# A change to a kernel

A Trainium2 kernel in raw Bass. Each change is traced through the code before it is run; then its result is given, and at the end why.

## The inputs

From the reference program:

~~~python
D_MODEL = 1024
BATCH = 1
SEQ = 256
DEPTH = 2
POOL_WINDOWS = (2, 4, 8, 16)
POOL_WIDTH = 512
POOL_GROUP = POOL_WIDTH // len(POOL_WINDOWS)
N_HEADS = 8
HEAD_DIM = 64
ATTN_WIDTH = N_HEADS * HEAD_DIM
MOBA_BLOCK = 256
MOBA_TOP_K = 3
Q_CHUNK = 64
ROPE_THETA = 10000.0
N_BRANCH = 2
IN_WIDTH = POOL_WIDTH + 3 * ATTN_WIDTH + N_BRANCH * D_MODEL
D_FF = 2816
EPS = 1e-6
NEG = -1e30
GRID_W = 64
NA_HEADS = 8
NA_HEAD_DIM = 64
NA_WIN_ROWS = 8
NA_WIN_COLS = 16
NA_W = NA_HEADS * NA_HEAD_DIM
RET_HEADS = 4
RET_QK_DIM = 128
RET_V_DIM = 256
RET_CHUNK = 128
RET_QK_W = RET_HEADS * RET_QK_DIM
RET_V_W = RET_HEADS * RET_V_DIM
ROPE_BASE = 10000.0
IN_SIZES = (NA_W, NA_W, NA_W, RET_QK_W, RET_QK_W, RET_V_W, RET_V_W, D_MODEL, D_MODEL)
IN_SPLITS = tuple(int(s) for s in np.cumsum(IN_SIZES)[:-1])
D_IN = int(sum(IN_SIZES))
CONV_W = 3
PLE_DIM = 256
LN_EPS = 1e-5
GN_EPS = 1e-6
DEEPNORM_ALPHA = (2.0 * DEPTH) ** 0.25
DEEPNORM_BETA = (8.0 * DEPTH) ** -0.25
def setup_inputs(seed=0):
    out = dict(first_inputs(seed))
    for name, value in second_inputs(seed + 1).items():
        if name != "x":
            out[name + "_2"] = value
    return out
def setup_inputs(seed=0):
    import zlib
    import numpy as np
    out = dict(_drawn_inputs(seed))
    spreads = {}
    factors = {'q_norm': 4.513,
     'k_norm': 4.336,
     'na_rpb_2': 59.161,
     'ret_decay_f_2': 24.512,
     'ret_decay_b_2': 24.624,
     'w_branch_a_2': 2.713,
     'conv_b_2': 8.0}
    for name, (base, spread) in spreads.items():
        noise = np.random.default_rng([zlib.crc32(name.encode()), seed]).standard_normal(out[name].shape)
        drawn = base * np.exp(spread * noise) if base else spread * noise
        out[name] = __import__('jax').numpy.asarray(drawn.astype(out[name].dtype))
    for name, factor in factors.items():
        out[name] = (out[name] * factor).astype(out[name].dtype)
    return out
~~~

## The kernel

This version passes the check below. Parts that the changes do not touch are left out, as marked.

~~~python
from contextlib import ExitStack
import numpy as np
import concourse.bass as bass
from concourse import mybir
F32 = mybir.dt.float32
F32R = mybir.dt.float32r
ACT = mybir.ActivationFunctionType
ALU = mybir.AluOpType
P = 128
T = 256
D = 1024
DT = D // P
TT = T // P
DEPTH = 2
# ... lines 15 to 17 left out
HALVES = HEADS // 2
WINDOWS = (2, 4, 8, 16)
POOL_EDGE = max(WINDOWS)
# ... lines 21 to 26 left out
ALPHA = (2.0 * DEPTH) ** 0.25
# ... lines 28 to 35 left out
MIX1 = 24
MIX2 = 42
# ... lines 38 to 44 stand in the diff
C_G1, C_B1, C_G2, C_B2, C_TAP, C_CONVB = 0, 8, 16, 24, 32, 32 + 3 * FT
C_LF = C_CONVB + FT
C_LB = C_LF + RET_HEADS
COLS2 = C_LB + RET_HEADS
K_IDENT, K_MEAN, K_HEAD = 0, P, 2 * P
# ... lines 50 to 57 left out
    def __init__(self, sem, hybrid, second=0, setup=0, between=0):
        self.sem = sem
        self.per = (hybrid, second)
        self.before = (setup, setup + DEPTH * hybrid + between)
class Place:
    def __init__(self, kind, layer):
        self.kind, self.layer = kind, layer
    def at(self, signal, n):
        return self.layer * signal.per[self.kind] + (signal.before[self.kind] + n)
# ... lines 67 to 69 left out
    for n, (kind, i) in enumerate((("A", 0), ("B", 0), ("A", 1), ("B", 1), ("D", 0))):
        step(kind, i, c0 + n, 0)
    with eng.Fori(0, PAIRS - 3) as turn:
        for n, (kind, lag) in enumerate((("A", 0), ("B", 0), ("D", 1))):
            step(kind, turn + (2 - lag), c0 + 5 + n, turn)
    for n, (kind, lag) in enumerate((("A", 0), ("B", 0), ("D", 1))):
        step(kind, PAIRS - 1 - lag, c0 + FFN_CHUNKS - 4 + n, 0)
    step("D", PAIRS - 1, c0 + FFN_CHUNKS - 1, 0)
def hybrid_and_neighbourhood_kernel(nc, xT, stream, cols1, cols2, pool_w, pT, rpb, consts, out):
    ctx = ExitStack()
    with ctx:
        def sb(name, shape, dt=F32):
            return ctx.enter_context(nc.sbuf_tensor(name, shape, dt))
        def sem(name):
            return ctx.enter_context(nc.semaphore(name))
        def signal(name, hybrid, second=0, setup=0, between=0):
            return Signal(sem(name), hybrid, second, setup, between)
# ... lines 87 to 90 left out
        in_parts = sb("in_parts", [P, 2, DT, T], F32R)
        in_hi, in_lo = in_parts[:, 0, :, :], in_parts[:, 1, :, :]
        att_hi = sb("att_hi", [P, HALVES, T], F32R)
        att_lo = sb("att_lo", [P, HALVES, T], F32R)
        br_parts = sb("br_parts", [P, 2, DT, T], F32R)
        br_hi, br_lo = br_parts[:, 0, :, :], br_parts[:, 1, :, :]
        hid_hi = sb("hid_hi", [P, 2, T], F32R)
        hid_lo = sb("hid_lo", [P, 2, T], F32R)
        ple_hi = sb("ple_hi", [P, 2, T], F32R)
        ple_lo = sb("ple_lo", [P, 2, T], F32R)
# ... lines 101 to 108 stand in the diff
        floor = sb("floor", [P, TT])
        k_floor = sb("k_floor", [P, TT])
        factor = sb("factor", [P, T])
        qk_var = sb("qk_var", [P, TT, 2 * HEADS])
        qk_rs = sb("qk_rs", [P, TT, 2 * HEADS])
        k_cols = sb("k_cols", [P, TT, 2 * P])
        stat = sb("stat", [P, 2, 8])
        group = sb("group", [P, 2, TT, 12])
        soft = sb("soft", [P, 2, TT, T])
        softT = sb("softT", [P, 2, TT, T])
# ... lines 119 to 125 left out
        area5 = sb("area5", [P, DT, T])
        work = area0
# ... lines 128 to 139 left out
        pool_both = area5[:, 0:4, :].rearrange("p a t -> p (a t)")
        pool_cur = area5[:, 4:6, :].rearrange("p a t -> p (a t)")
# ... lines 142 to 146 left out
        ple_out = area3
        ple_gate = area1
# ... lines 149 to 155 stand in the diff
        up_two = ctx.enter_context(nc.psum_tensor("up_two", [P, 2, 2, T], F32))
        banks += [gate_two[:, 0, :, :], gate_two[:, 1, :, :], up_two[:, 0, :, :], up_two[:, 1, :, :]]
# ... lines 158 to 169 left out
        mean_of = konst[:, K_MEAN:K_MEAN + P]
# ... lines 171 to 175 left out
        earlier = konst[:, K_DIST + TT * T:K_DIST + 2 * TT * T]
# ... lines 177 to 189 left out
        small_set = sem("small_set")
# ... lines 191 to 219 left out
        acc_done = signal("acc_done", 2 * (HALVES - 1), HALVES - 1)
# ... lines 221 to 246 left out
        merged_lo = signal("merged_lo", 4, 4)
# ... lines 248 to 277 left out
        ret_ready = signal("ret_ready", 0, RET_HEADS)
        ple_split_hi = signal("ple_split_hi", 0, 1)
# ... lines 280 to 290 stand in the diff
        ln_rstd = signal("ln_rstd", 0, 2)
        ln_scaled = signal("ln_scaled", 0, 2 * DT)
# ... lines 293 to 318 left out
        def _(pool):
            pool.memset(softT[:, 0, 0, :], 0.0).then_inc(warm_set, 1)
            pool.memset(eps6, EPS).then_inc(small_set, 1)
            pool.memset(eps5, LN_EPS).then_inc(small_set, 1)
            pool.memset(minus_half, -0.5).then_inc(small_set, 1)
# ... lines 324 to 329 stand in the diff
                                          if len(base.shape) > 2 else minus_half.broadcast_to([P, TT]), ALU.pow)
            def rest(out, whole, upper):
                return pool.tensor_tensor(out, whole, upper.bitcast(F32), ALU.subtract)
# ... lines 333 to 339 stand in the diff
                here = Place(0, layer)
                norm(here, 0)
# ... lines 342 to 351 left out
                for k in range(len(WINDOWS)):
# ... lines 353 to 356 left out
                    pool.tensor_tensor(sums[k % 2][:, k:4, back:T], src[:, k:4, back:T], src[:, k:4, 0:T - back],
                                       ALU.add).then_inc(pool_step.sem, 1)
# ... lines 359 to 361 left out
                for b in range(2):
                    first = sums[b][:, b:4:2, 0:POOL_EDGE]
                    pool.tensor_tensor(first, first, edge[:, b:4:2, :], ALU.mult).then_inc(pool_step.sem, 1)
                pool.wait_ge(pool_step.sem, here.at(pool_step, 10))
                for g in range(len(WINDOWS)):
                    pool.tensor_tensor(sums[g % 2][:, g, :], sums[g % 2][:, g, :],
                                       small[:, 3 + g:4 + g].broadcast_to([P, T]), ALU.mult).then_inc(pool_step.sem, 1)
# ... lines 369 to 373 left out
            def load_tables(l, n):
# ... lines 375 to 380 left out
                pool.tensor_tensor(rows, rows, masks, ALU.add).then_inc(bias_ready.sem, 1)
            pool.wait_ge(pool_y.sem, DEPTH)
            load_tables(0, 1)
            for layer in range(DEPTH):
# ... lines 385 to 388 left out
                for h in range(RET_HEADS):
                    pool.tensor_tensor(decays[:, h, :], later, cur[:, C_LF + h:C_LF + h + 1].broadcast_to([P, TT * T]),
                                       ALU.mult).then_inc(dist_step.sem, 1)
                    pool.tensor_tensor(backward[:, h, :], earlier, cur[:, C_LB + h:C_LB + h + 1].broadcast_to([P, TT * T]),
                                       ALU.mult).then_inc(dist_step.sem, 1)
# ... lines 394 to 408 left out
                rest(ple_lo[:, :, :], ple_in[:, :, :], ple_hi[:, :, :]).then_inc(ple_split.sem, 1)
# ... lines 410 to 416 left out
        def _(act):
# ... lines 418 to 420 left out
            def chunk_done(here, c, turn=0):
                act.wait_ge(w_used[c % SLOTS], here.uses(c, turn) + 1)
            def split_after(here, c, turn=0):
                split_hi(c % SLOTS, here.uses(c, turn) + 1)
# ... lines 425 to 484 left out
            def turn_halves(here, n, two):
# ... lines 486 to 488 left out
                for at in range(0, P, half):
                    other = at + half if at // half % 2 == 0 else at - half
                    act.dma_start(place[at:at + half], two[other:other + half]).then_inc(qk_turned[n % 2].sem, 16)
# ... lines 492 to 511 left out
            act.wait_ge(small_set, SMALL)
# ... lines 513 to 520 left out
            for layer in range(DEPTH):
# ... lines 522 to 527 left out
                for m in range(MIX1):
# ... lines 529 to 531 left out
                    if m < 4:
# ... lines 533 to 537 left out
                        act.activation(qk_sq[:, m % 2, :], flat(bank[:, :, :]), ACT.Square).then_inc(qk_sq_ready.sem, 1)
# ... lines 539 to 610 left out
            for layer in range(DEPTH):
# ... lines 612 to 617 left out
                def shifted_upper(n, col_b):
                    for k in range(DT):
                        act.wait_ge(ln_scaled.sem, here.at(ln_scaled, DT * n + k + 1))
                        act.activation(br_hi[:, k, :], work[:, k, :], ACT.Identity,
                                       bias=cur[:, col_b + k:col_b + k + 1]).then_inc(xs_hi.sem, 1)
                def shifted(n, col_b):
                    for k in range(DT):
# ... lines 625 to 637 stand in the diff
                        act.wait_ge(x_new.sem, here.at(x_new, 0))
                    bank = banks[4 + m % 2 if m < 38 else m - 34]
# ... lines 640 to 645 left out
                    elif m < 10:
                        two = ret_qk[:, 2 * (m - 6):2 * (m - 5), :]
                        act.activation(two, bank[:, :, :], ACT.Copy).then_inc(mix_evac.sem, 1)
# ... lines 649 to 682 left out
                    if 0 <= m - 18 < RET_HEADS:
                        h = m - 18
                        split_after(here, m)
# ... lines 686 to 688 left out
                    if m == 24:
                        act.wait_ge(ple_in_sem, (layer + 1) * 16)
                        act.activation(ple_hi[:, :, :], ple_in[:, :, :], ACT.Copy).then_inc(ple_split_hi.sem, 1)
                    if 28 <= m < 31:
                        split_after(here, m)
                        merged_upper(here, merged2, br_hi, m - 28)
# ... lines 695 to 703 stand in the diff
                            e = act.activation(ple_out[:, 2 * a:2 * a + 2, :], banks[4 + a][:, :, :], ACT.Copy)
                        e.then_inc(mix_evac.sem, 1)
                        variance(0)
                        shifted_upper(0, C_B1)
                    elif m == 37:
                        split_after(here, m)
# ... lines 710 to 712 left out
                        shifted(0, C_B1)
                    elif not 0 <= m - 18 < RET_HEADS:
                        split_after(here, m)
                def step(kind, i, c, turn):
# ... lines 717 to 719 left out
                    if kind == "A":
                        lower_half(up_gate, gate_two).then_inc(gate_part.sem, 1)
                        act.wait_ge(gate_sum.sem, here.at(gate_sum, i + 1))
                        for a in range(2):
                            mid = cur[:, bass.ds(i * 2 + (C_TAP + FT + a), 1)]
                            add = cur[:, bass.ds(i * 2 + (C_CONVB + a), 1)]
                            e = act.activation(glu_a[:, a, :], up_gate[:, a, :], ACT.Identity, bias=add, scale=mid)
                        e.then_inc(gate_act.sem, 1)
                    if kind == "B":
# ... lines 729 to 736 left out
                        for a in range(2):
                            mid = cur[:, bass.ds(i * 2 + (C_TAP + FT + FT // 2 + a), 1)]
                            add = cur[:, bass.ds(i * 2 + (C_CONVB + FT // 2 + a), 1)]
# ... lines 740 to 745 left out
                        if c == CHUNKS[1] - 3:
                            if layer < DEPTH - 1:
                                split_after(here, c, turn)
# ... lines 749 to 753 left out
                    elif c == CHUNKS[1] - 2:
                        if layer < DEPTH - 1:
                            chunk_done(here, c, turn)
                            split_after(here, c, turn)
# ... lines 758 to 764 stand in the diff
                shifted(1, C_B2)
        @block.vector
        def _(dve):
            def split_lo(s, uses):
                dve.wait_ge(hi_ready[s], uses + 1)
                dve.tensor_tensor(w_lo[:, s, :], raw[:, s, :], w_hi[:, s, :].bitcast(F32), ALU.subtract
                                  ).then_inc(lo_ready[s], 1)
            def chunk_done(here, c, turn=0):
                dve.wait_ge(w_used[c % SLOTS], here.uses(c, turn) + 1)
            def split_after(here, c, turn=0):
                split_lo(c % SLOTS, here.uses(c, turn) + 1)
# ... lines 776 to 783 left out
            def sum_squares(here, n):
                first = squares_of[n][:, 0:2, :]
                for j in range(1, HALVES):
# ... lines 787 to 789 left out
                    dve.tensor_tensor(first, first, squares_of[n][:, 2 * j:2 * j + 2, :], ALU.add).then_inc(sq_sum.sem, 1)
            def norm_factor(here, n):
                dve.wait_ge(rstd_ready.sem, here.at(rstd_ready, n + 1))
                dve.tensor_copy(factor[:, :], rstd_norms[n]).then_inc(factor_ready.sem, 1)
                dve.wait_ge(factor_ready.sem, here.at(factor_ready, n + 1))
            def merged_lower(here, j, merged, upper, lower):
                dve.wait_ge(merged_hi.sem, here.at(merged_hi, j + 1))
                rest(lower[:, 2 * j:2 * j + 2, :], merged[:, 2 * j:2 * j + 2, :], upper[:, 2 * j:2 * j + 2, :]
                     ).then_inc(merged_lo.sem, 1)
# ... lines 799 to 804 left out
            def ffn(here, c0, f, n_next, next_gains):
                final = c0 + FFN_CHUNKS - 1
                def scaled_gate(i):
                    dve.wait_ge(gate_sum.sem, here.at(gate_sum, i + (f * PAIRS + 1)))
                    dve.tensor_tensor(glu_a, glu_a, factors, ALU.mult).then_inc(gate_scaled.sem, 1)
                def scaled_up(i):
                    dve.wait_ge(up_sum.sem, here.at(up_sum, i + (f * PAIRS + 1)))
                    dve.tensor_tensor(glu_b, glu_b, factors, ALU.mult).then_inc(up_scaled.sem, 1)
                def product(i):
                    dve.wait_ge(up_scaled.sem, here.at(up_scaled, i + (f * PAIRS + 1)))
                    dve.wait_ge(gate_act.sem, here.at(gate_act, i + (f * PAIRS + 1)))
                    dve.tensor_tensor(hidden, glu_a, glu_b, ALU.mult).then_inc(prod_ready.sem, 1)
                def step(kind, i, c, turn):
# ... lines 818 to 846 left out
                    elif c == final:
                        for j in range(HALVES):
                            if j < HALVES - 1:
                                dve.wait_ge(acc_done.sem, here.at(acc_done, f * (HALVES - 1) + j + 1))
                            else:
                                chunk_done(here, c)
                            two = x[:, 2 * j:2 * j + 2, :]
                            dve.scalar_tensor_tensor(out=two, in0=banks[j][:, :, :], scalar=0.5, in1=two, op0=ALU.mult,
                                                     op1=ALU.add).then_inc(x_ready.sem, 1)
# ... lines 856 to 889 left out
            def turn_pairs(here, n, two, cos, sin):
# ... lines 891 to 893 left out
                dve.tensor_tensor(turned, turned, table(sin), ALU.mult).then_inc(qk_sin.sem, 1)
                dve.tensor_tensor(two, two, table(cos), ALU.mult).then_inc(qk_cos.sem, 1)
                dve.wait_ge(qk_sin.sem, here.at(qk_sin, n + 1))
                dve.wait_ge(qk_cos.sem, here.at(qk_cos, n + 1))
                dve.tensor_tensor(two, two, turned, ALU.add).then_inc(qk_ready.sem, 1)
# ... lines 899 to 912 left out
            for layer in range(DEPTH):
# ... lines 914 to 916 left out
                for m in range(MIX1):
# ... lines 918 to 926 left out
                    if 6 <= m < 16:
                        branch, j = (m - 8) // HALVES, (m - 8) % HALVES
                        out = u[:, 2 * (m - 6):2 * (m - 5), :] if m < 8 else gates1[branch][:, 2 * j:2 * j + 2, :]
                        dve.tensor_tensor(out, banks[4 + m % 2][:, :, :], factors, ALU.mult).then_inc(mix_scaled.sem, 1)
# ... lines 931 to 935 left out
                    if 3 <= m < 7:
                        p = m - 3
                        two = qk[:, 2 * p:2 * p + 2, :]
                        turn_pairs(here, p, two, K_COS1, K_SIN1)
                        if p >= 2:
                            dve.wait_ge(qk_ready.sem, here.at(qk_ready, p + 1))
                            dve.wait_ge(k_spread.sem, here.at(k_spread, p - 1))
                            dve.tensor_tensor(two, two, banks[p][:, :, :], ALU.mult).then_inc(k_normed.sem, 1)
# ... lines 944 to 980 left out
                    if m >= 20:
                        j = m - 20
                        two = x[:, 2 * j:2 * j + 2, :]
                        dve.tensor_tensor(two, two, banks[j][:, :, :], ALU.add).then_inc(x_ready.sem, 1)
# ... lines 985 to 996 left out
            dve.tensor_tensor(last[:, :, 0:RET_HEADS], steps[3][:, :, 0:RET_HEADS], steps[2][:, :, 0:RET_HEADS],
                              ALU.subtract).then_inc(decay_step, 1)
            dve.tensor_tensor(last[:, :, RET_HEADS:], steps[2][:, :, RET_HEADS:], steps[3][:, :, RET_HEADS:],
                              ALU.subtract).then_inc(decay_step, 1)
            dve.wait_ge(decay_step, 3)
            for layer in range(DEPTH):
# ... lines 1003 to 1020 stand in the diff
                        dve.scalar_tensor_tensor(out=br_lo[:, k, :], in0=work[:, k, :],
                                                 scalar=cur[:, col_b + k:col_b + k + 1],
                                                 in1=br_hi[:, k, :].bitcast(F32), op0=ALU.add, op1=ALU.subtract
# ... lines 1024 to 1029 stand in the diff
                        if lower and k >= 3:
                            shifted_lower(k - 3)
                    if lower:
                        for k in range(DT - 3, DT):
                            shifted_lower(k)
                for m in range(MIX2):
                    chunk_done(here, m)
# ... lines 1037 to 1054 left out
                    if 0 <= m - 18 < RET_HEADS:
# ... lines 1056 to 1058 left out
                        dve.tensor_tensor(gated, gated, banks[6][:, :, :], ALU.mult).then_inc(ret_y.sem, 1)
# ... lines 1060 to 1088 left out
                    if 28 <= m < 32:
# ... lines 1090 to 1093 left out
                        dve.tensor_tensor(part, part, banks[j % 2][:, :, :], ALU.mult).then_inc(branch_evac.sem, 1)
                        dve.wait_ge(branch_evac.sem, here.at(branch_evac, 3 + j))
                        dve.tensor_tensor(merged2[:, f:f + 2, :], merged2[:, f:f + 2, :], part, ALU.add
                                          ).then_inc(merged_ready.sem, 1)
                        if j >= 1:
# ... lines 1099 to 1110 stand in the diff
                        dve.wait_ge(mix_evac.sem, here.at(mix_evac, 29 + j))
                        dve.tensor_tensor(flat(two), flat(two), ple_gate[:, j % 2, :], ALU.mult).then_inc(ple_mul.sem, 1)
                        dve.wait_ge(ple_mul.sem, here.at(ple_mul, j + 1))
                        dve.scalar_tensor_tensor(out=x[:, 2 * j:2 * j + 2, :], in0=x[:, 2 * j:2 * j + 2, :], scalar=ALPHA,
                                                 in1=two, op0=ALU.mult, op1=ALU.add).then_inc(base_ready.sem, 1)
                    if m >= 8 and m % 2 == 0 and (m - 8) // 2 < HALVES:
                        attention_lower(here, (m - 8) // 2)
# ... lines 1118 to 1128 stand in the diff
                    for a in range(2):
                        w = cur[:, bass.ds(i * 2 + (first + a), 1)]
                        e = dve.scalar_tensor_tensor(out=out[:, a, 1:T], in0=bank[:, a, 0:T - 1], scalar=w,
                                                     in1=out[:, a, 1:T], op0=ALU.mult, op1=ALU.add)
                    e.then_inc(left.sem, 1)
                    dve.wait_ge(left.sem, here.at(left, n))
                    for a in range(2):
                        w = cur[:, bass.ds(i * 2 + (first + 2 * FT + a), 1)]
# ... lines 1137 to 1139 left out
                def step(kind, i, c, turn):
# ... lines 1141 to 1149 left out
                    if kind == "B":
# ... lines 1151 to 1163 left out
                        dve.tensor_tensor(hidden, glu_a, glu_b, ALU.mult).then_inc(prod_ready.sem, 1)
# ... lines 1165 to 1169 left out
                        hidden_lower(here, i + 1)
                    if c < CHUNKS[1] - 3 or c == CHUNKS[1] - 3 and layer < DEPTH - 1:
# ... lines 1172 to 1188 stand in the diff
                layer_norm(1, C_G2, C_B2, layer < DEPTH - 1)
        @block.tensor
        def _(pe):
            def take(here, c, turn=0):
                pe.wait_ge(lo_ready[c % SLOTS], here.uses(c, turn) + 1)
            def product(out, whi, wlo, xhi, xlo, start, stop):
                pe.matmul(out, whi, xlo, start=start, stop=False, skip_group_check=True)
                pe.matmul(out, wlo, xhi, start=False, stop=False, skip_group_check=True)
                return pe.matmul(out, whi, xhi, start=False, stop=stop, skip_group_check=True)
            def features(c, outs, hi, lo, tiles, k_first=None, fresh=True, stop=True, tile_done=None):
                s, width = c % SLOTS, len(outs) * P
                def one(f, k):
                    at = k * width + f * P
                    return product(outs[f], w_hi[:, s, at:at + P], w_lo[:, s, at:at + P], hi[:, k, :], lo[:, k, :],
                                   start=fresh and k == 0 and f % 2 == 0, stop=stop and k == tiles - 1)
                if k_first is not None:
                    for k in range(tiles):
                        k_first(k)
                        for f in range(len(outs)):
                            e = one(f, k)
                else:
                    for f in range(len(outs)):
                        for k in range(tiles):
                            e = one(f, k)
                        if tile_done and f < len(outs) - 1:
                            tile_done(f, e)
                return e.then_inc(w_used[s], 1)
            def halves(c, pair, parts, k_first=lambda k: None):
                s = c % SLOTS
                for k in range(DT):
                    k_first(k)
                    for f in range(2):
                        at = k * 2 * P + f * P
                        pe.matmul(pair[:, f, :, :], w_hi[:, s, at:at + P], parts[:, :, k, :], start=k == 0, stop=False,
                                  skip_group_check=True)
# ... lines 1224 to 1226 left out
            def two(bank):
# ... lines 1228 to 1237 left out
            def square_mean(here, n):
# ... lines 1239 to 1241 left out
                for a in range(TT):
                    for f in range(2):
                        e = pe.matmul(means[n][:, a:a + 1], squares_of[n][:, f, a * P:(a + 1) * P], mean_of[:, 0:1],
                                      start=f == 0, stop=f == 1, skip_group_check=True)
                e.then_inc(ss_ready.sem, 1)
            def spread(out, cols):
                for a in range(TT):
                    e = pe.matmul(out[:, a * P:(a + 1) * P], cols(a), ident, start=True, stop=True, skip_group_check=True)
# ... lines 1250 to 1255 stand in the diff
                    for k in range(2):
                        at = k * D + t * P
                        e = product(acc[t], w_hi[:, s, at:at + P], w_lo[:, s, at:at + P], att_hi[:, k, :],
# ... lines 1259 to 1264 stand in the diff
                        take(here, c, turn)
                    if kind == "D":
# ... lines 1267 to 1269 left out
                        else:
                            features(c, acc, hid_hi, hid_lo, 2, fresh=c == c0 + 4, stop=False)
# ... lines 1272 to 1303 left out
            def weigh_values(here, j, keys):
# ... lines 1305 to 1308 left out
                for k in range(TT):
                    n = P * sum(k * P < keys[a] for a in range(TT))
                    for half in range(2):
                        rows = slice(HEAD_DIM * half, HEAD_DIM * (half + 1))
                        h = 2 * j + half
                        e = pe.matmul(banks[7][rows, j % 2, T - n:T], v_tok[:, k, h * HEAD_DIM:(h + 1) * HEAD_DIM],
                                      flat(softT[:, half, :, :])[:, at:at + n], start=k == 0, stop=k == TT - 1,
                                      skip_group_check=True)
# ... lines 1317 to 1322 left out
            for layer in range(DEPTH):
# ... lines 1324 to 1328 left out
                def norm_start(n, c0):
# ... lines 1330 to 1340 left out
                    def start(c):
                        k_first = unscaled(n) if c == c0 else spread_at if c == c0 + 2 else None
                        if layer == 0 and n == 0 and c < 2:
                            k_first = first_pieces(c)
# ... lines 1345 to 1358 left out
                for m in range(MIX1):
# ... lines 1360 to 1377 left out
                    elif 16 <= m < 20:
                        at = (0, 2, 4, 2)[m - 16]
                        outs = two(banks[at]) + two(banks[at + 1])
                        hi, lo = (in_hi, in_lo) if m < 18 else (att_hi, att_lo)
                        features(c, outs, hi, lo, HALVES, tile_done=second_half if m == 19 else None)
                    elif m == 20:
                        features(c, two(banks[m - 20]), in_hi, in_lo, DT, k_first=lambda k: pe.wait_ge(
                            merged_lo.sem, here.at(merged_lo, k // 2 + 1)))
# ... lines 1386 to 1406 left out
                    if m == 10:
                        pe.wait_ge(pool_d.sem, here.at(pool_d, 4))
                        pe.wait_ge(pool_w_ready.sem, here.at(pool_w_ready, 1))
                        for g in range(4):
                            e = pe.matmul(banks[g // 2][:, g % 2, :], pool_cur[:, g * P:(g + 1) * P], sums[g % 2][:, g, :],
                                          start=True, stop=True, skip_group_check=True)
# ... lines 1413 to 1418 left out
                        pe.wait_ge(k_normed.sem, here.at(k_normed, 2))
                        scores(here, (m - 7) // 2, CAUSAL_KEYS)
# ... lines 1421 to 1440 stand in the diff
                    spread_factor(rstd_ln).then_inc(ln_rstd.sem, 1)
                def settled(n):
# ... lines 1443 to 1447 left out
                for m in range(MIX2):
# ... lines 1449 to 1468 left out
                    if m == 0:
                        features(m, two(bank), br_hi, br_lo, DT, k_first=settled(-1))
                    elif m in (4, 5) or 10 <= m < 14:
                        tokens(m, bank, br_hi, br_lo)
                    elif m in (22, 23):
# ... lines 1474 to 1476 left out
                        features(m, two(banks[at]) + two(banks[at + 1]), att_hi, att_lo, HALVES)
                    elif 28 <= m < 32:
# ... lines 1479 to 1492 stand in the diff
                    elif m == 38:
                        features(m, two(bank), br_hi, br_lo, DT, k_first=settled(0))
                    else:
                        features(m, two(bank), br_hi, br_lo, DT)
# ... lines 1497 to 1512 left out
                    if 0 <= m - 16 < RET_HEADS:
# ... lines 1514 to 1517 left out
                        for a in range(TT):
                            for k in range(TT):
                                e = pe.matmul(banks[h % 2][:, a, :], softT[:, h % 2, k, a * P:(a + 1) * P],
                                              ret_v[:, k, h * RET_V:(h + 1) * RET_V], start=k == 0, stop=k == TT - 1,
                                              skip_group_check=True)
# ... lines 1523 to 1532 left out
                def up_start(c):
                    if c < MIX2 + 2:
                        pe.wait_ge(mix_evac.sem, here.at(mix_evac, 30 if c == MIX2 else 32))
# ... lines 1536 to 1542 stand in the diff
def _constants():
    f32 = np.float32
# ... lines 1545 to 1582 left out
        at = i * T + (D_FF if kind == "B" else 0)
# ... lines 1584 to 1588 left out
def _columns(w, n, first=0):
# ... lines 1590 to 1654 left out
~~~

## The check

Each version is built for the chip and then run in the instruction-level simulator with its race detector on. The run must end, and the outputs must be finite and agree with the reference within bounds. A version can fail by a data race, a semaphore race, a deadlock, NaN or inf, wrong values, a read of memory that it has not written, or a refusal by the build. The simulator fills memory that was never written with NaN and refuses most reads of bytes that still belong to an earlier tile.

## Change 1, to the kernel above

~~~diff
--- before.py
+++ after.py
@@ -38,7 +38,7 @@
 CHUNKS = (2 * FFN_CHUNKS + MIX1, MIX2 + FFN_CHUNKS)
 USES = tuple(c // SLOTS for c in CHUNKS)
 STREAM = DEPTH * sum(CHUNKS)
-SMALL = 4 + len(WINDOWS)
+SMALL = 5 + len(WINDOWS)
 C_FFN1, C_MIX, C_FFN2, C_GATE, C_SCALE, C_Q, C_K = 0, 8, 16, 24, 40, 44, 45
 COLS1 = 46
 FT = 2 * D_FF // P
@@ -101,8 +101,9 @@
         konst = sb("konst", [P, CONSTS])
         col1 = sb("col1", [P, DEPTH + 1, COLS1])
         col2 = sb("col2", [P, DEPTH, COLS2])
-        small = sb("small", [P, 8])
+        small = sb("small", [P, 9])
         eps6, eps5, minus_half, floor0 = small[:, 0:1], small[:, 1:2], small[:, 2:3], small[:, 7:8]
+        minus_part = small[:, 8:9]
         decay = sb("decay", [P, 4, DEPTH * 2 * RET_HEADS])
         ms = sb("ms", [P, TT])
         rs = sb("rs", [P, TT])
@@ -149,7 +150,8 @@
         up_other = area1[:, 0, :].rearrange("p (a t) -> p a t", a=2)
         turned_places = ((softT[:, 0, :, :], softT[:, 1, :, :]), (ret_turn, ret_turn2[:, :, :]))
         backward = area3[:, :, :].rearrange("p (h m) t -> p h (m t)", h=RET_HEADS)
-        z_pairs = area5[:, 0:2, :]
+        c_sums = area5[:, 0:2, :]
+        offset_sq = factor
         decays = area5[:, :, :].rearrange("p (h m) t -> p h (m t)", h=RET_HEADS)
         banks = [ctx.enter_context(nc.psum_tensor(f"bank{b}", [P, 2, T], F32)) for b in range(4)]
         gate_two = ctx.enter_context(nc.psum_tensor("gate_two", [P, 2, 2, T], F32))
@@ -280,11 +282,19 @@
         ple_split = signal("ple_split", 0, 1)
         ple_mul = signal("ple_mul", 0, 4)
         base_ready = signal("base_ready", 0, 4)
-        z_ready = signal("z_ready", 0, 2 * HALVES)
-        z_sum = signal("z_sum", 0, 4)
-        mu_ready = signal("mu_ready", 0, 2)
+        first_done = signal("first_done", 0, 1)
+        z_ready = signal("z_ready", 0, 4)
+        shift_ready = signal("shift_ready", 0, 2)
+        x_shifted = signal("x_shifted", 0, 2 * (HALVES - 1))
         c_ready = signal("c_ready", 0, 2 * HALVES)
         c_sq = signal("c_sq", 0, 2 * HALVES)
+        c_sum1 = signal("c_sum1", 0, 2)
+        c_sum2 = signal("c_sum2", 0, 2)
+        csq_sum1 = signal("csq_sum1", 0, 2)
+        csq_sum2 = signal("csq_sum2", 0, 4)
+        offset_ready = signal("offset_ready", 0, 2)
+        offset_squared = signal("offset_squared", 0, 2)
+        centred = signal("centred", 0, 2 * HALVES)
         var_ready = signal("var_ready", 0, 2)
         ln_var = signal("ln_var", 0, 2)
         ln_rs = signal("ln_rs", 0, 2)
@@ -324,6 +334,7 @@
             for g, w in enumerate(WINDOWS):
                 pool.memset(small[:, 3 + g:4 + g], 1.0 / w).then_inc(small_set, 1)
             pool.memset(floor0, HEAD_DIM * EPS * EPS).then_inc(small_set, 1)
+            pool.memset(minus_part, -1.0 / P).then_inc(small_set, 1)
             pool.wait_ge(small_set, SMALL)
             def power(out, base):
                 return pool.tensor_tensor(out, base, minus_half.unsqueeze(1).broadcast_to([P, *base.shape[1:]])
@@ -333,7 +344,13 @@
             def norm(here, n):
                 pool.wait_ge(ms_ready.sem, here.at(ms_ready, n + 1))
                 power(rs[:, :], ms[:, :]).then_inc(rs_ready.sem, 1)
+            def first_sums(here, n):
+                pool.wait_ge(c_ready.sem, here.at(c_ready, HALVES * n + 2))
+                pool.tensor_tensor(c_sums, x[:, 0:2, :], x[:, 2:4, :], ALU.add).then_inc(c_sum1.sem, 1)
+                pool.wait_ge(c_sq.sem, here.at(c_sq, HALVES * n + 2))
+                pool.tensor_tensor(work[:, 0:2, :], work[:, 0:2, :], work[:, 2:4, :], ALU.add).then_inc(csq_sum1.sem, 1)
             def layer_norm(here, n):
+                first_sums(here, n)
                 pool.wait_ge(ln_var.sem, here.at(ln_var, n + 1))
                 power(rs[:, :], ms[:, :]).then_inc(ln_rs.sem, 1)
             for layer in range(DEPTH):
@@ -625,13 +642,16 @@
                         act.wait_ge(ln_scaled.sem, here.at(ln_scaled, DT * n + k + 1))
                         act.activation(x[:, k, :], work[:, k, :], ACT.Identity, bias=cur[:, col_b + k:col_b + k + 1]
                                        ).then_inc(x_new.sem, 1)
-                def centred_squares(n):
+                def shifted_squares(n, pairs):
                     if n == 1:
                         act.wait_ge(x_new.sem, here.at(x_new, DT))
-                    for j in range(HALVES):
+                    for j in pairs:
                         act.wait_ge(c_ready.sem, here.at(c_ready, HALVES * n + j + 1))
                         act.activation(work[:, 2 * j:2 * j + 2, :], x[:, 2 * j:2 * j + 2, :], ACT.Square
                                        ).then_inc(c_sq.sem, 1)
+                def offset_square(n):
+                    act.wait_ge(offset_ready.sem, here.at(offset_ready, n + 1))
+                    act.activation(offset_sq[:, :], banks[6][:, 1, :], ACT.Square).then_inc(offset_squared.sem, 1)
                 for m in range(MIX2):
                     chunk_done(here, m)
                     if m == 0 and layer:
@@ -695,9 +715,16 @@
                     elif m == 31:
                         merged_upper(here, merged2, br_hi, m - 28)
                         split_after(here, m)
-                    elif m == 35:
+                    elif m == 33:
                         split_after(here, m)
-                        centred_squares(0)
+                        shifted_squares(0, (0, 1))
+                    elif m in (34, 35):
+                        if m == 34:
+                            split_after(here, m)
+                        shifted_squares(0, (m - 32,))
+                        if m == 35:
+                            split_after(here, m)
+                            offset_square(0)
                     elif m == 36:
                         split_after(here, m)
                         for a in range(2):
@@ -758,7 +785,8 @@
                     elif not final:
                         split_after(here, c, turn)
                 ffn_walk(act, MIX2, step)
-                centred_squares(1)
+                shifted_squares(1, range(HALVES))
+                offset_square(1)
                 variance(1)
                 if layer < DEPTH - 1:
                     shifted_upper(1, C_B2)
@@ -1003,18 +1031,48 @@
                 here = Place(1, layer)
                 cur = col2[:, layer, :]
                 split_lo(2, here.uses(2))
-                def centred(n):
-                    dve.wait_ge(mu_ready.sem, here.at(mu_ready, n + 1))
-                    mu = banks[6][:, 0:1, :].broadcast_to([P, 2, T])
+                away = banks[6][:, 0:1, :].broadcast_to([P, 2, T])
+                def first_tile(n, k):
+                    if n == 0:
+                        e = dve.scalar_tensor_tensor(out=x[:, k, :], in0=x[:, k, :], scalar=ALPHA, in1=banks[0][:, k, :],
+                                                     op0=ALU.mult, op1=ALU.add)
+                    else:
+                        e = dve.tensor_tensor(x[:, k, :], x[:, k, :], banks[0][:, k, :], ALU.add)
+                    e.then_inc(z_ready.sem, 1)
+                def first_shifted(n):
+                    dve.wait_ge(shift_ready.sem, here.at(shift_ready, n + 1))
+                    dve.wait_ge(z_ready.sem, here.at(z_ready, 2 * n + 2))
+                    dve.tensor_tensor(x[:, 0:2, :], x[:, 0:2, :], away, ALU.add).then_inc(c_ready.sem, 1)
+                def input_shifted(n, j):
+                    two = x[:, 2 * j:2 * j + 2, :]
+                    if n == 0:
+                        e = dve.scalar_tensor_tensor(out=two, in0=two, scalar=ALPHA, in1=away, op0=ALU.mult, op1=ALU.add)
+                    else:
+                        e = dve.tensor_tensor(two, two, away, ALU.add)
+                    e.then_inc(x_shifted.sem, 1)
+                def pair_shifted(n, j):
+                    two = x[:, 2 * j:2 * j + 2, :]
+                    dve.wait_ge(x_shifted.sem, here.at(x_shifted, (HALVES - 1) * n + j))
+                    dve.tensor_tensor(two, two, banks[j][:, :, :], ALU.add).then_inc(c_ready.sem, 1)
+                def shifted_sum(n):
+                    dve.wait_ge(c_sum1.sem, here.at(c_sum1, n + 1))
+                    dve.wait_ge(c_ready.sem, here.at(c_ready, HALVES * n + 3))
+                    dve.tensor_tensor(c_sums, c_sums, x[:, 4:6, :], ALU.add).then_inc(c_sum2.sem, 1)
+                def square_sums(n):
+                    first = work[:, 0:2, :]
+                    for j in (2, 3):
+                        if j == 2:
+                            dve.wait_ge(csq_sum1.sem, here.at(csq_sum1, n + 1))
+                        else:
+                            dve.wait_ge(csq_sum2.sem, here.at(csq_sum2, 2 * n + 1))
+                        dve.wait_ge(c_sq.sem, here.at(c_sq, HALVES * n + j + 1))
+                        dve.tensor_tensor(first, first, work[:, 2 * j:2 * j + 2, :], ALU.add).then_inc(csq_sum2.sem, 1)
+                def centre(n):
+                    offset = banks[6][:, 1:2, :].broadcast_to([P, 2, T])
+                    dve.wait_ge(offset_ready.sem, here.at(offset_ready, n + 1))
                     for j in range(HALVES):
                         two = x[:, 2 * j:2 * j + 2, :]
-                        dve.tensor_tensor(two, two, mu, ALU.subtract).then_inc(c_ready.sem, 1)
-                def pair_sum(n, j):
-                    dve.wait_ge(z_ready.sem, here.at(z_ready, HALVES * n + j + 1))
-                    if j == 2:
-                        dve.wait_ge(z_sum.sem, here.at(z_sum, 2 * n + 1))
-                    dve.tensor_tensor(z_pairs, x[:, 0:2, :] if j == 1 else z_pairs, x[:, 2 * j:2 * j + 2, :], ALU.add
-                                      ).then_inc(z_sum.sem, 1)
+                        dve.tensor_tensor(two, two, offset, ALU.subtract).then_inc(centred.sem, 1)
                 def layer_norm(n, col, col_b, lower=True):
                     def shifted_lower(k):
                         dve.wait_ge(xs_hi.sem, here.at(xs_hi, DT * n + k + 1))
@@ -1024,6 +1082,8 @@
                                                  ).then_inc(xs_ready.sem, 1)
                     dve.wait_ge(ln_rstd.sem, here.at(ln_rstd, n + 1))
                     for k in range(DT):
+                        if k % 2 == 0:
+                            dve.wait_ge(centred.sem, here.at(centred, HALVES * n + k // 2 + 1))
                         dve.scalar_tensor_tensor(out=work[:, k, :], in0=x[:, k, :], scalar=cur[:, col + k:col + k + 1],
                                                  in1=rstd_ln, op0=ALU.mult, op1=ALU.mult
                                                  ).then_inc(ln_scaled.sem, 1)
@@ -1099,12 +1159,20 @@
                             merged_lower(here, j - 1, merged2, br_hi, br_lo)
                         if j == HALVES - 1:
                             merged_lower(here, j, merged2, br_hi, br_lo)
-                    if 32 <= m < 36:
-                        two = x[:, 2 * (m - 32):2 * (m - 31), :]
-                        dve.scalar_tensor_tensor(out=two, in0=two, scalar=ALPHA, in1=banks[m - 32][:, :, :], op0=ALU.mult,
-                                                 op1=ALU.add).then_inc(z_ready.sem, 1)
-                        if m in (33, 34):
-                            pair_sum(0, m - 32)
+                    if m == 32:
+                        for k in range(2):
+                            first_tile(0, k)
+                    elif m == 33:
+                        first_shifted(0)
+                        for j in range(1, HALVES):
+                            input_shifted(0, j)
+                        pair_shifted(0, 1)
+                    elif m == 34:
+                        pair_shifted(0, 2)
+                        shifted_sum(0)
+                    elif m == 35:
+                        pair_shifted(0, 3)
+                        square_sums(0)
                     if m >= 38:
                         j = m - 38
                         two = ple_out[:, 2 * j:2 * j + 2, :]
@@ -1118,11 +1186,11 @@
                     if 0 <= m - 5 < HEADS:
                         softmax_weights(here, m - 5, ALL_KEYS)
                     if m == 35:
-                        centred(0)
+                        centre(0)
                         split_after(here, m)
                     elif m == 36:
+                        layer_norm(0, C_G1, C_B1)
                         split_after(here, m)
-                        layer_norm(0, C_G1, C_B1)
                     elif not 0 <= m - 16 < RET_HEADS:
                         split_after(here, m)
                 def taps(out, bank, i, first, left, done, n):
@@ -1172,17 +1240,24 @@
                         split_after(here, c, turn)
                     elif final:
                         dve.wait_ge(base_ready.sem, here.at(base_ready, 4))
-                        for j in range(HALVES):
-                            if j < HALVES - 1:
-                                dve.wait_ge(acc_done.sem, here.at(acc_done, j + 1))
-                            else:
-                                chunk_done(here, c)
-                            two = x[:, 2 * j:2 * j + 2, :]
-                            dve.tensor_tensor(two, two, banks[j][:, :, :], ALU.add).then_inc(z_ready.sem, 1)
-                            if j in (1, 2):
-                                pair_sum(1, j)
+                        dve.wait_ge(first_done.sem, here.at(first_done, 1))
+                        first_tile(1, 0)
+                        dve.wait_ge(acc_done.sem, here.at(acc_done, 1))
+                        first_tile(1, 1)
+                        first_shifted(1)
+                        input_shifted(1, 1)
+                        input_shifted(1, 2)
+                        dve.wait_ge(acc_done.sem, here.at(acc_done, 2))
+                        pair_shifted(1, 1)
+                        input_shifted(1, 3)
+                        dve.wait_ge(acc_done.sem, here.at(acc_done, 3))
+                        pair_shifted(1, 2)
+                        shifted_sum(1)
+                        chunk_done(here, c)
+                        pair_shifted(1, 3)
+                        square_sums(1)
                 ffn_walk(dve, MIX2, step)
-                centred(1)
+                centre(1)
                 if layer < DEPTH - 1:
                     chunk_done(here, CHUNKS[1] - 2)
                     split_after(here, CHUNKS[1] - 2)
@@ -1250,6 +1325,10 @@
                 return e
             def spread_factor(out):
                 return spread(out, lambda a: rs[:, a:a + 1].broadcast_to([P, P]))
+            def shift(here, n):
+                pe.wait_ge(z_ready.sem, here.at(z_ready, 2 * n + 1))
+                pe.matmul(banks[6][:, 0, :], minus_part.broadcast_to([P, P]), x[:, 0, :], start=True, stop=True
+                          ).then_inc(shift_ready.sem, 1)
             def ffn_final(here, c, f):
                 s = c % SLOTS
                 for t in range(DT):
@@ -1259,6 +1338,11 @@
                                     att_lo[:, k, :], start=False, stop=k == 1)
                     if t % 2:
                         e.then_inc(acc_done.sem if t < DT - 1 else w_used[s], 1)
+                    if here.kind == 1:
+                        if t == 0:
+                            e.then_inc(first_done.sem, 1)
+                        elif t == 1:
+                            shift(here, 1)
             def ffn(here, c0, f, start, parts):
                 def step(kind, i, c, turn):
                     if not (here.kind == 0 and here.layer == 0 and f == 0 and c in (0, 1)):
@@ -1421,20 +1505,26 @@
                 ffn(here, FFN_CHUNKS + MIX1, 1, norm_start(2, FFN_CHUNKS + MIX1), br_parts)
             for layer in range(DEPTH):
                 here = Place(1, layer)
-                def mean(n):
-                    pe.wait_ge(z_sum.sem, here.at(z_sum, 2 * n + 2))
+                def offset(n):
+                    pe.wait_ge(c_sum2.sem, here.at(c_sum2, n + 1))
                     for f in range(2):
-                        pe.matmul(banks[6][:, 0, :], mean_of, z_pairs[:, f, :], start=f == 0, stop=False)
-                    pe.wait_ge(z_ready.sem, here.at(z_ready, HALVES * (n + 1)))
-                    for f in (DT - 2, DT - 1):
-                        e = pe.matmul(banks[6][:, 0, :], mean_of, x[:, f, :], start=False, stop=f == DT - 1)
-                    e.then_inc(mu_ready.sem, 1)
+                        pe.matmul(banks[6][:, 1, :], mean_of, c_sums[:, f, :], start=f == 0, stop=False,
+                                  skip_group_check=True)
+                    pe.wait_ge(c_ready.sem, here.at(c_ready, HALVES * (n + 1)))
+                    for f in range(2):
+                        e = pe.matmul(banks[6][:, 1, :], mean_of, x[:, DT - 2 + f, :], start=False, stop=f == 1,
+                                      skip_group_check=True)
+                    e.then_inc(offset_ready.sem, 1)
                 def variance(n):
-                    for f in range(DT):
-                        pe.wait_ge(c_sq.sem, here.at(c_sq, HALVES * n + f // 2 + 1))
+                    pe.wait_ge(csq_sum2.sem, here.at(csq_sum2, 2 * n + 2))
+                    for f in range(2):
                         for a in range(TT):
-                            e = pe.matmul(banks[7][:, 0, a:a + 1], work[:, f, a * P:(a + 1) * P], mean_of[:, 0:1],
-                                          start=f == 0 and a == 0, stop=f == DT - 1, skip_group_check=True)
+                            pe.matmul(banks[7][:, 0, a:a + 1], work[:, f, a * P:(a + 1) * P], mean_of[:, 0:1],
+                                      start=f == 0 and a == 0, stop=False, skip_group_check=True)
+                    pe.wait_ge(offset_squared.sem, here.at(offset_squared, n + 1))
+                    for a in range(TT):
+                        e = pe.matmul(banks[7][:, 0, a:a + 1], offset_sq[:, a * P:(a + 1) * P], minus_part,
+                                      start=False, stop=True, skip_group_check=True)
                     e.then_inc(var_ready.sem, 1)
                 def ln_factor(n):
                     pe.wait_ge(ln_rs.sem, here.at(ln_rs, n + 1))
@@ -1479,14 +1569,13 @@
                         features(m, two(banks[m % 2]), in_hi, in_lo, DT)
                     elif 32 <= m < 36:
                         features(m, two(banks[m - 32]), br_hi, br_lo, DT, k_first=None if m > 32 else lambda k: pe.wait_ge(
-                            merged_lo.sem, here.at(merged_lo, k // 2 + 1)))
-                        if m == 35:
-                            mean(0)
+                            merged_lo.sem, here.at(merged_lo, k // 2 + 1)),
+                                 tile_done=(lambda f, e: shift(here, 0)) if m == 33 else None)
                     elif m in (36, 37):
                         at = 4 if m == 36 else 2
                         outs = two(banks[at]) + two(banks[at + 1])
                         if m == 36:
-                            features(m, outs, ple_hi, ple_lo, 2)
+                            features(m, outs, ple_hi, ple_lo, 2, k_first=lambda k: offset(0) if k == 1 else None)
                             variance(0)
                         else:
                             features(m, outs, ple_hi, ple_lo, 2, k_first=lambda k: ln_factor(0) if k == 1 else None)
@@ -1536,7 +1625,7 @@
                         halves(c, gate_two if c == MIX2 else up_two, br_parts)
                     return c < MIX2 + 2
                 ffn(here, MIX2, 0, up_start, br_parts)
-                mean(1)
+                offset(1)
                 variance(1)
                 ln_factor(1)
     return nc
~~~

### Trace

1. Hunks in order.
- `SMALL` becomes 9; `small` becomes [P, 9], `minus_part` is column 8, with a new Pool memset.
- `z_pairs` is renamed `c_sums` (area5[:, 0:2]); `offset_sq` aliases `factor`.
- `z_ready` goes from 8 to 4 per layer; `z_sum` and `mu_ready` go; ten signals are added.
- Pool `first_sums` writes `c_sums` and `work[:, 0:2]`.
- ACT `shifted_squares` is spread over m=33..35; `offset_square` reads banks[6][:, 1].
- DVE gets shift, sum and `centre` helpers; `layer_norm` waits on `centred`; at m=36 `split_after` moves behind `layer_norm`; the final FFN step is rewritten.
- PE `shift` writes banks[6][:, 0], `offset` writes banks[6][:, 1] (called inside m=36), `variance` is rebuilt.

2. `small_set`: three fixed memsets, four windows, `floor0`, `minus_part` make 9. PE reads `minus_part` after `z_ready`, far downstream of Pool's and ACT's waits on `SMALL`.

3. Arithmetic. `shift` gives s = -(1/128) × the sum over tile 0's partitions, per token, on all partitions. c = z + s on every pair. `offset` sums tiles 0..5 through `c_sums` plus tiles 6, 7 against `mean_of`, giving mean(c). `variance` gives E[c²], then adds the sum over 128 partitions of offset² × (-1/128) = -offset². The offset is small after the shift, so little cancels. `centre` subtracts the offset. This equals the old layer norm.

4. Counts per layer. `z_ready` 2+2=4; `c_ready` (1+3)×2=8; `x_shifted` 6; `c_sq` 8; `csq_sum2` 4; `centred` 8; `first_done` 1. For n=1, `pair_shifted` waits on 4, 5, 6, and `input_shifted(1, 1..3)` is issued before each. All match the declarations. In `ffn_final` the t=0 matmul carries only `first_done`, since `t % 2` is 0.

5. Can the waits form a cycle for n=0? PE m=33 runs `shift` after f=0 and needs `z_ready` 1, from DVE m=32, which needs only chunk 32. PE m=36 at k=1 needs `c_sum2` 1 (DVE m=34, after Pool's `c_sum1`) and `c_ready` 4 (DVE m=35). It also needs chunk 36 split: ACT does that at m=33 before its `c_ready` waits, DVE at the end of m=33; `split_lo(2, ...)` before the loop points to three slots. DVE `square_sums(0)` needs `c_sq` 4, which ACT gives at m=35 before its split. `centre(0)` needs `offset_ready`, independent of DVE's later split for chunk 38. DVE m=36 `layer_norm` needs `ln_rstd` from PE m=37, k=1; chunk 37's lower split was done at m=34. The split for chunk 39 follows `layer_norm`, and PE needs it at m=39. ACT m=35 `offset_square` waits on `offset_ready` after its split. The chain is acyclic.

6. For n=1: PE waits inside `ffn_final` at t=1 for `z_ready` 3. DVE gives it after `base_ready` 4 and `first_done`. The start of that `step` is left out; the old branch waited on `acc_done` before `chunk_done`, so no early wait on the final chunk's end is shown. No cycle appears.

7. Does bank 0 collide in the final step? `first_done` fires on the last t=0 matmul, and DVE then runs `first_tile(1, 0)`, reading `banks[0][:, 0, :]`. PE continues without a wait into t=1, writing `acc[1]`. The definition of `acc` is left out, but the printed lines pin it down: `acc_done` fires at odd t, and after `acc_done` j+1 the DVE reads `banks[j][:, :, :]` whole, so `acc[0]` and `acc[1]` are the two halves of banks[0]. `banks[0]` is [P, 2, 256] fp32, 2048 bytes per partition, one bank. The only PE wait, `z_ready` 3 in `shift`, comes after the t=1 matmuls are issued. So the DVE read of columns 0..255 and six PE matmuls into columns 256..511 of bank 0, all 128 partitions, have no order between them. The Trainium skill, "PSUM — Partial Sum Buffer", states that two engines on the same bank and quadrant collide even on disjoint columns, and that guards must go by bank. This is an unordered pair on every run, first met at the end of layer 0 of the second stage.

8. Bank 6, n=0. `offset` first writes banks[6][:, 1] after `c_sum2` 1. DVE's reads of `away` are `first_shifted` (covered by `c_ready` 1) and `input_shifted` 1..3 at m=33. `pair_shifted(0, 2)` waits on `x_shifted` 2 only, and the wait on 3 comes at m=35, after `shifted_sum(0)`. Is the read in `input_shifted(0, 3)` ordered before the PE write? It is issued four instructions before `shifted_sum` on the DVE, whose queue the same page calls strict FIFO, and the increment fires on completion of `shifted_sum`. No semaphore names it directly, so this rests on queue order; it is a weaker concern than step 7. `start=True` in `offset` clears bits only, and `away` keeps its data.

9. Bank 6 again: do two readers meet? After `offset_ready` n+1, ACT `offset_square` reads `banks[6][:, 1, :]` and DVE `centre` reads `banks[6][:, 1:2, :]`. Both wait on the same value and neither waits on the other: DVE never waits on `offset_squared`, and ACT never waits on `centred` before this read. At m=35 DVE waits on `offset_ready` in `centre(0)` and ACT waits on it in `offset_square(0)`, so nothing keeps the two reads apart. The Trainium skill, "PSUM — Partial Sum Buffer", counts a ScalarE read with a VectorE read of one bank and quadrant as a collision. The old code had only the DVE reading the mean. This occurs at m=35 of layer 0, earlier than step 7.

10. `centre` overwrites x. ACT's squares of all pairs are complete, since `square_sums` waited on `c_sq` 3 and 4. PE's reads of x[6], x[7] are covered by `offset_ready`; Pool's read of x[0:4] by `c_sum1`. `first_shifted` overwrites x[0] only after `shift_ready`. These close.

11. `work` and `c_sums`. Pool adds `work[2:4]` after `c_sq` 2; DVE continues after `csq_sum1`, then `csq_sum2`. `layer_norm` rewrites `work` after `ln_rstd`, downstream of `variance`. ACT now writes `work[0:4]` at m=33; other users of area0 are left out. Pool writes area5[0:2] after `c_ready` 2, about when the old `pair_sum` did. `offset_sq` is rewritten for n=1 long after `variance(0)` read it, through the `ln_scaled` chain.

12. Accumulation bits. `offset(0)` sits inside m=36, whose outputs are banks 4 and 5; its start clears bank 6 only. In bank 7, column 1's first matmul finds a clear bit and overwrites, then accumulates. `shift(1)` and the m=33 `shift(0)` reuse bank 6; the earlier readers' waits there are partly left out. Pool touches no PSUM, and each DVE op has at most one PSUM input.

13. Weighing. Counts, liveness and arithmetic hold. Two unordered PSUM bank pairs follow from printed lines: ACT read against DVE read of bank 6 at m=35, and DVE read against PE write of bank 0 in the final step. The first is met first; the second involves a write and stands even if reads alone are tolerated. The forecast is a data race as a PSUM bank conflict, with the residual chance that the detector goes by address only.

Verdict before the run: it fails with a data race (chance of passing: 14 in 100).

### Result

The version failed with a data race.

~~~text
PsumBankConflict: PSUM bank conflict (core 0): Activation READ(up_two) and the earlier DVE READ(up_two) both use PSUM bank 6, partitions 0-31, and nothing orders them: the earlier instruction is DVE instruction #995 and engine Activation is only synchronized with DVE instructions through #989.
Prior Instruction I-3744 : DVE TensorTensor out=[dt.float32@x_set+1536:[[2048, 128], [1, 512]]] in=[dt.float32@x_set+1536:[[2048, 128], [1, 512]], dt.float32@up_two_set+256:[[1024, 128], [0, 2], [1, 256]]] op=AluOpType.subtract  update:S[centred]++1
Current Instruction I-1460 : ACT Activation wait:S[offset_ready]>=1 out=[dt.float32@factor_set:[[256, 128], [1, 256]]] in=[dt.float32@up_two_set+256:[[1024, 128], [1, 256]], 0, 1, 0] func=ActivationFunctionType.Square  update:S[offset_squared]++1
~~~

## Trying a fix

Step 9 found this fault. DVE #995 is `centre(0)`'s last subtract (x offset 1536, tiles 6 and 7); Activation, synchronized through #989, is `offset_square(0)` at `offset_ready` 1. Both read bank 6. `centre` must wait for `offset_squared`. Step 7's bank 0 pair also needs `acc_done` 1 before `first_tile(1, 0)`.

~~~diff
--- before.py
+++ after.py
@@ -1070,5 +1070,5 @@
                 def centre(n):
                     offset = banks[6][:, 1:2, :].broadcast_to([P, 2, T])
-                    dve.wait_ge(offset_ready.sem, here.at(offset_ready, n + 1))
+                    dve.wait_ge(offset_squared.sem, here.at(offset_squared, n + 1))
                     for j in range(HALVES):
                         two = x[:, 2 * j:2 * j + 2, :]
@@ -1242,6 +1242,6 @@
                         dve.wait_ge(base_ready.sem, here.at(base_ready, 4))
                         dve.wait_ge(first_done.sem, here.at(first_done, 1))
+                        dve.wait_ge(acc_done.sem, here.at(acc_done, 1))
                         first_tile(1, 0)
-                        dve.wait_ge(acc_done.sem, here.at(acc_done, 1))
                         first_tile(1, 1)
                         first_shifted(1)
~~~

`offset_squared` follows ACT's read, which itself follows `offset_ready`, so `centre` stays behind the PE write too. ACT never needs `centre` before that square, and PE gives `acc_done` 1 before `shift(1)` waits, so neither wait closes a cycle. Counts are unchanged. The remaining risk lies in left-out lines: `rstd_ln` may share bank 6, where `ln_factor` is no longer behind `centre`, and earlier users of `work` or `factor` are unseen. Chance of passing: 77 in 100.

The patched version passed the check.

The run confirms both waits together, without a deadlock; it was not run on a chip. The `offset_squared` wait cures the fault. The `offset_squared` hunk was not tested alone, so no run shows step 7's pair. `first_tile(1, 0)` gives up its overlap with the t=1 matmuls, and the `first_done` wait before it now adds nothing. The forecast's risk about `rstd_ln`, a guess at left-out lines, did not show.

## Why change 1 failed

The rule comes from the Trainium skill, "PSUM — Partial Sum Buffer": two engines on one bank and quadrant collide, reads against reads included. That page reports status 1004 and wrong read data when the accesses overlap, so a chip can be harmed too. Before the change, `centred` was the only printed reader of the mean in that bank.

The trace in hindsight. Step 9 decided it, with the pair, the bank and the place (layer 0, n=0).

The result settles part of step 13's doubt: the message names a bank conflict and objects to two readers. Both read the same columns, so it does not test disjoint columns such as those of step 7. Step 8's reliance on DVE queue order was accepted by the checker, as those n=0 lines are unchanged in the patched version; on a chip it is not run. Step 7's bank 0 conflict was not reached by the first run and is not run on its own; the patched version lacks it.

Step 7 inferred `acc` from the `acc_done` waits, step 5 inferred three slots, and step 3 assumed the value of `mean_of`. Steps 6, 11 and 12 rested partly on left-out lines.

To carry over. When a raw Bass change lets two engines access one PSUM bank and quadrant, reads included and whatever the columns, check that waits, direct or through a chain, order one access after the other's completion. A shared wait on the producer's semaphore leaves two readers unordered with each other.
